# A change to a kernel

A Trainium2 kernel in Tile. Each change is traced through the code before it is run; then its result is given, and at the end why.

## The inputs

From the reference program:

~~~python
D_MODEL = 2048
BATCH = 1
SEQ = 256
DEPTH = 2
N_A_LAYERS = DEPTH // 2
N_B_LAYERS = DEPTH - N_A_LAYERS
EPS = 1e-6
SSM_EXPAND = 2
D_INNER = SSM_EXPAND * D_MODEL
SSM_HEAD_DIM = 64
SSM_HEADS = D_INNER // SSM_HEAD_DIM
SSM_GROUPS = 8
SSM_HEADS_PER_GROUP = SSM_HEADS // SSM_GROUPS
D_STATE = 128
CONV_WIDTH = 4
SSD_CHUNK = 128
D_BC = SSM_GROUPS * D_STATE
D_XBC = D_INNER + 2 * D_BC
D_IN_PROJ = D_INNER + D_XBC + SSM_HEADS
ATT_HEAD_DIM = 128
ATT_HEADS = D_MODEL // ATT_HEAD_DIM
D_ATT = ATT_HEADS * ATT_HEAD_DIM
Q_BLOCK = 128
FFN_MULT_OF = 256
D_FF = -(-8 * D_MODEL // (3 * FFN_MULT_OF)) * FFN_MULT_OF
kernel_name = 'yoco_mamba2_fox_hybrid'
_drawn_inputs = setup_inputs
def setup_inputs(seed: int = 0) -> dict:
    key = jax.random.key(seed)
    ks = jax.random.split(key, 24)
    f32 = jnp.float32
    def nrm(k, shape, scale):
        return jax.random.normal(k, shape, f32) * scale
    def gain(k, shape):
        return 1.0 + 0.02 * jax.random.normal(k, shape, f32)
    x = nrm(ks[0], (BATCH, SEQ, D_MODEL), 1.0)
    a_norm_w = gain(ks[1], (N_A_LAYERS, D_MODEL))
    a_in_proj = nrm(ks[2], (N_A_LAYERS, D_MODEL, D_IN_PROJ), D_MODEL ** -0.5)
    a_conv_w = nrm(ks[3], (N_A_LAYERS, CONV_WIDTH, D_XBC), CONV_WIDTH ** -0.5)
    a_conv_b = nrm(ks[4], (N_A_LAYERS, D_XBC), 0.02)
    dt0 = jnp.exp(jax.random.uniform(ks[5], (N_A_LAYERS, SSM_HEADS), f32, math.log(1e-3), math.log(1e-1)))
    a_dt_bias = dt0 + jnp.log(-jnp.expm1(-dt0))
    a_A_log = jnp.log(jax.random.uniform(ks[6], (N_A_LAYERS, SSM_HEADS), f32, 1.0, 16.0))
    a_D = 1.0 + 0.1 * jax.random.normal(ks[7], (N_A_LAYERS, SSM_HEADS), f32)
    a_gnorm_w = gain(ks[8], (N_A_LAYERS, D_INNER))
    a_out_proj = nrm(ks[9], (N_A_LAYERS, D_INNER, D_MODEL), D_INNER ** -0.5)
    kv_norm_w = gain(ks[10], (D_MODEL,))
    w_kvf = nrm(ks[11], (D_MODEL, 2 * D_ATT + ATT_HEADS), D_MODEL ** -0.5)
    b_f = jax.random.uniform(ks[12], (ATT_HEADS,), f32, 1.0, 4.0)
    k_norm_w = gain(ks[13], (ATT_HEAD_DIM,))
    b_norm_w = gain(ks[14], (N_B_LAYERS, D_MODEL))
    w_q = nrm(ks[15], (N_B_LAYERS, D_MODEL, D_ATT), D_MODEL ** -0.5)
    q_norm_w = gain(ks[16], (N_B_LAYERS, ATT_HEAD_DIM))
    w_o = nrm(ks[17], (N_B_LAYERS, D_ATT, D_MODEL), D_ATT ** -0.5)
    ffn_norm_w = gain(ks[18], (DEPTH, D_MODEL))
    w_gate_up = nrm(ks[19], (DEPTH, D_MODEL, 2 * D_FF), D_MODEL ** -0.5)
    w_down = nrm(ks[20], (DEPTH, D_FF, D_MODEL), D_FF ** -0.5)
    return {'x': x, 'a_norm_w': a_norm_w, 'a_in_proj': a_in_proj, 'a_conv_w': a_conv_w,
            'a_conv_b': a_conv_b, 'a_dt_bias': a_dt_bias, 'a_A_log': a_A_log, 'a_D': a_D,
            'a_gnorm_w': a_gnorm_w, 'a_out_proj': a_out_proj, 'kv_norm_w': kv_norm_w,
            'w_kvf': w_kvf, 'b_f': b_f, 'k_norm_w': k_norm_w, 'b_norm_w': b_norm_w,
            'w_q': w_q, 'q_norm_w': q_norm_w, 'w_o': w_o, 'ffn_norm_w': ffn_norm_w,
            'w_gate_up': w_gate_up, 'w_down': w_down}
def setup_inputs(seed=0):
    import zlib
    import numpy as np
    out = dict(_drawn_inputs(seed))
    spreads = {}
    factors = {'a_gnorm_w': 3.396,
     'kv_norm_w': 8.0,
     'k_norm_w': 8.0,
     'b_norm_w': 8.0,
     'q_norm_w': 8.0,
     'ffn_norm_w': 3.52}
    for name, (base, spread) in spreads.items():
        noise = np.random.default_rng([zlib.crc32(name.encode()), seed]).standard_normal(out[name].shape)
        drawn = base * np.exp(spread * noise) if base else spread * noise
        out[name] = jnp.asarray(drawn.astype(out[name].dtype))
    for name, factor in factors.items():
        out[name] = (out[name] * factor).astype(out[name].dtype)
    return out
~~~

## The kernel

This version passes the check below. Parts that the changes do not touch are left out, as marked.

~~~python
from collections import deque
from contextlib import ExitStack
import concourse.bass as bass
import concourse.tile as tile
from concourse import mybir
from concourse.masks import make_identity, make_upper_triangular
from concourse._compat import with_exitstack
F32 = mybir.dt.float32
F32R = mybir.dt.float32r
AF = mybir.ActivationFunctionType
ALU = mybir.AluOpType
AX = mybir.AxisListType
PSUM = bass.MemoryType.PSUM
DRAM = bass.MemoryType.DRAM
P = 128
T = 256
NT = T // P
DM = 2048
KD = DM // P
NB = 512
DI = 4096
G = 8
NH = 64
HPG = NH // G
HD = 64
DFF = 5632
NFB = DFF // NB
AH = 16
EPS = 1e-6
# ... lines 30 to 41 stand in the diff
C_CW = 114
# ... lines 43 to 92 stand in the diff
        while not (t.evac if evac else t.done):
# ... lines 94 to 100 stand in the diff
class Slot:
    def __init__(self):
        self.tile, self.task = None, None
class Unit:
    def __init__(self, blk, kg, src, width, pieces):
        self.blk, self.kg, self.src, self.width, self.pieces = blk, kg, src, width, pieces
        self.raw = None
class Block:
    def __init__(self, xs, done, fills=None, wcol=None):
        self.xs, self.done, self.fills, self.wcol = xs, done, fills, wcol
        self.units, self.ps, self.task = [], None, None
@with_exitstack
def kernel_body(ctx: ExitStack, tc: tile.TileContext, xT_d, x_d, cols_d, rows_d, wdt_d, win_d,
                     wout_d, gu0_d, dn0_d, wq_d, wk_d, wf_d, wv_d, wo_d, gu1_d, dn1_d, out_d):
    nc = tc.nc
    ctx.enter_context(tc.manual_schedule())
    const = ctx.enter_context(tc.tile_pool(name="const", bufs=1))
    slots = ctx.enter_context(tc.tile_pool(name="slots", bufs=15))
    wraw = ctx.enter_context(tc.tile_pool(name="wraw", bufs=RAW))
    wspl = ctx.enter_context(tc.tile_pool(name="wspl", bufs=SPL))
    work = ctx.enter_context(tc.tile_pool(name="work", bufs=4))
    phase = ctx.enter_context(tc.tile_pool(name="phase", bufs=1))
# ... lines 123 to 130 left out
    def slot(shape, dtype=F32, name="sl"):
        return slots.tile(shape, dtype, tag="slot", name=nm(name))
    def bank(shape):
        return mis.tile(shape, F32, tag="mis", name=nm("mis"))
    def tok(name):
        return work.tile([P, NB], F32, tag="tok", name=nm(name))
    def tiny(width, name):
        return small.tile([P, width], F32, tag=f"{name}{width}", name=nm(name))
    flow = Flow()
    spawn = flow.spawn
    def split_hi(hi, src, scal=None):
        if scal is None:
# ... lines 143 to 145 left out
    def split_lo(hi, lo, src, scal=None):
        if scal is None:
            nc.vector.tensor_tensor(out=lo, in0=src, in1=hi.bitcast(F32), op=ALU.subtract)
        else:
            nc.vector.scalar_tensor_tensor(out=lo, in0=src, scalar=scal, in1=hi.bitcast(F32),
                                           op0=ALU.mult, op1=ALU.subtract)
# ... lines 152 to 157 left out
    table = const.tile([P, 8], F32, name="table")
    nc.vector.memset(table, 0.0)
    nc.scalar.copy(out=table, in_=table)
# ... lines 161 to 172 left out
    h = const.tile([P, NT, DM], F32, name="h")
    def col(i):
        return cols[:, i:i + 1]
    blocks = []
    def wide(xs, src, done, fills=None, wcol=None):
        b = Block(xs, done, fills, wcol)
        for kg in range(len(xs)):
            b.units.append(Unit(b, kg, src[kg].rearrange("p (k n) -> p k n", n=NB), NB, [[0, 1], [2, 3]]))
        blocks.append(b)
    def narrow(xs, src, width, done, wcol=None):
        b = Block(xs, done, None, wcol)
        b.units.append(Unit(b, 0, src, width, [list(range(KT * len(xs)))]))
        blocks.append(b)
    def slot_of(s):
        flow.finish(s.task)
        return s.tile
    def load(u, apart=False, before=None):
        n = sum(len(p) for p in u.pieces)
        u.raw = wraw.tile([P, n, u.width], F32, tag="wraw", name=nm("wraw"))
        for ks in u.pieces if apart else [range(n)]:
            if before is not None:
                before(ks)
# ... lines 195 to 200 stand in the diff
        wcol = u.blk.wcol
        if wcol is None:
            split(hi, lo, raw)
        elif u.width == NB:
            for i, k in enumerate(ks):
                split(hi[:, i, :], lo[:, i, :], raw[:, i, :], col(wcol + u.kg * KT + k))
        else:
            nc.vector.tensor_tensor(out=raw, in0=raw, in1=cols[:, wcol:wcol + n].unsqueeze(2).to_broadcast([P, n, u.width]),
                                    op=ALU.mult)
            split(hi, lo, raw)
        return hi, lo
    def stream(pre_load, pre_split):
        pieces = [(u, ks) for b in blocks for u in b.units for ks in u.pieces]
        units = [u for b in blocks for u in b.units]
        parts = {}
        loaded = [0]
        def load_to(n):
            while loaded[0] < min(n, len(units)):
                i = loaded[0]
                if i in pre_load:
                    pre_load[i]()
                load(units[i], i < 2, load_x0 if i == 0 else None)
                loaded[0] += 1
        def split_to(n):
            for i in range(len(parts), min(n, len(pieces))):
                u, ks = pieces[i]
                if i in pre_split:
                    pre_split[i]()
                parts[i] = split_piece(u, ks)
                if ks is u.pieces[-1]:
                    load_to(units.index(u) + 1 + RAW)
        load_to(RAW)
        split_to(SPL - 1)
        held = deque()
        for i, (u, ks) in enumerate(pieces):
            b = u.blk
            nk = KT * len(b.xs)
            split_to(i + SPL)
            hi, lo = parts[i]
            if u.width < NB:
                psT = bank([u.width, T])
                for k in ks:
                    s = slot_of(b.xs[k // KT])
                    xh, xl = s[:, 0, k % KT, :], s[:, 1, k % KT, :]
# ... lines 245 to 250 stand in the diff
                held.append(b)
                if len(held) > 2:
                    flow.finish(held.popleft().task, evac=True)
                b.ps = [acc.tile([P, u.width], F32, tag="acc", name=nm("acc")) for _ in range(NT)]
            last = u is b.units[-1] and ks is u.pieces[-1]
            order = [(j, t) for j in range(len(ks)) for t in range(NT)]
            if last:
                order = [(j, t) for t in range(NT) for j in range(len(ks))]
            for n, (j, t) in enumerate(order):
                k = u.kg * KT + ks[j]
                s = slot_of(b.xs[k // KT])
                xh = s[:, 0, k % KT, t * P:(t + 1) * P]
                xl = s[:, 1, k % KT, t * P:(t + 1) * P]
                nc.tensor.matmul(b.ps[t], lhsT=xh, rhs=hi[:, j, :], start=k == 0, stop=False)
# ... lines 265 to 270 stand in the diff
                if b.fills is not None:
                    b.fills.task = b.task
        for q in (flow.urgent, flow.mid, flow.lazy):
            while q:
                flow.finish(q[-1])
                q.popleft()
    def rsqrt_of(ss, n, width):
        ms = tiny(width, "ms")
        nc.vector.tensor_scalar(out=ms, in0=ss, scalar1=1.0 / n, scalar2=EPS, op0=ALU.mult, op1=ALU.add)
        r = tiny(width, "rs")
        nc.gpsimd.tensor_tensor(out=r, in0=ms, in1=mhalf[:, :width], op=ALU.pow)
        return r
    def sumsq(src, out1):
        nc.scalar.activation(tok("junk"), src, AF.Square, accum_out=out1)
    def to_slot(dst, src, wcol):
        s = dst.tile = slot([P, 2, KT, T], F32R, "xT")
        for half in range(2):
            ps = bank([P, 2, T])
# ... lines 289 to 298 stand in the diff
                    split_hi(s[:, 0, k, :], ps[:, f, :], col(wcol + k))
# ... lines 300 to 306 stand in the diff
    def softplus(v, n):
        tmp = tok("sp")
# ... lines 309 to 331 stand in the diff
        r = [None]
        def done(j):
            def run(ps):
# ... lines 335 to 347 stand in the diff
                    r[0] = rsqrt_of(tot, DM, NT)
            return run
        for j in range(4):
            wide(xs, w_d[j], done(j), nxt[j])
        return nxt, r
    def ffn_up(xs, r, gu_d):
        acts = [Slot() for _ in range(NFB)]
        sg = {}
        def gate(nb):
            def run(ps):
                sg[nb] = []
                for t in range(NT):
# ... lines 360 to 366 stand in the diff
                s = sg[nb]
# ... lines 368 to 376 stand in the diff
            wide(xs, gu_d[2 * nb], gate(nb))
            wide(xs, gu_d[2 * nb + 1], up(nb), acts[nb])
        return acts
    ssm = phase.tile([P, 8, NH], F32, tag="c2", name="ssm")
    dt, a_t, acum = ssm[:, 0:2, :], ssm[:, 2:4, :], ssm[:, 4:6, :]
    aneg, ea = ssm[:, 6, :], ssm[:, 7, :]
    acT_d = dram.tile([NH, T], F32, name="acT_d")
    rstd = const.tile([P, NT], F32, name="rstd")
    xs1 = [Slot() for _ in range(4)]
    xraw = [None] * 4
    def load_x(kg):
        if kg % 2 == 0:
            xraw[kg] = slot([P, 2, KT, T], F32, "xraw")
            xraw[kg + 1] = xraw[kg]
        if kg > 0:
            nc.sync.dma_start(out=xraw[kg][:, kg % 2], in_=xT_d[:, kg * KT:(kg + 1) * KT, :])
    def load_x0(ks):
        nc.sync.dma_start(out=xraw[0][:, 0, ks[0]:ks[-1] + 1], in_=xT_d[:, ks[0]:ks[-1] + 1, :])
    def split_x(kg):
        def run():
# ... lines 397 to 415 stand in the diff
                nc.tensor.matmul(ps[:, t, :], lhsT=red[:, a, t * P:(t + 1) * P], rhs=ones[:, 0:2],
                                 start=a == 0, stop=a == 1)
# ... lines 418 to 424 stand in the diff
    def dt_done(psT):
        ps = yield from turn(psT, NH)
        for t in range(NT):
# ... lines 428 to 473 stand in the diff
            for f in range(2):
# ... lines 475 to 497 stand in the diff
        def run(ps):
# ... lines 499 to 516 stand in the diff
    ssd_task = [None] * G
    def x_done(g):
        def run(ps):
            if g % 2 == 0:
                xs_pair[g // 2] = slot([P, 2, NT, NB], F32, "xs")
            xf = slot([P, 4, T], F32, "xf")
            yield from conv_block(ps, 4 * g, xf)
            spawn(x_back(g, xf), flow.mid)
# ... lines 525 to 538 stand in the diff
    def per_head(ap):
        return ap.unsqueeze(2).to_broadcast([P, HPG, HD])
    def ssd(g):
        hs = slice(g * HPG, (g + 1) * HPG)
        bt, ct = bc[0][:, g], bc[1][:, g]
# ... lines 544 to 631 stand in the diff
            nc.sync.dma_start(out=h[:, t], in_=x_v[:, t])
    for i in range(2):
        wide(xs1, win_d[i], bc_done(i))
    narrow(xs1, wdt_d, NH, dt_done)
    for i in range(2, 4):
        wide(xs1, win_d[i], bc_done(i))
    for g in range(G):
        wide(xs1, win_d[4 + g], x_done(g))
    for g in range(G):
        wide(xs1, win_d[12 + g], z_done(g))
    xs2, r2 = out_stage(ys, wout_d, C_F0)
    act0 = ffn_up(xs2, r2, gu0_d)
    xsq, r3 = out_stage(act0, dn0_d, None)
    qT, kT, cub, oT = [None] * 2, [None] * 2, [None] * 2, [Slot() for _ in range(4)]
    at = {}
    def qk_done(j, wc, dst):
        def run(ps):
            if dst is qT and j == 0:
                r3sq = at["r3sq"] = phase.tile([P, NT], F32, tag="r3sq", name="r3sq")
                nc.vector.tensor_tensor(out=r3sq, in0=r3[0], in1=r3[0], op=ALU.mult)
                at["r3"] = phase.tile([P, NT], F32, tag="r3", name="r3")
                nc.vector.tensor_copy(out=at["r3"], in_=r3[0])
            if j % 2 == 0:
                dst[j // 2] = slot([P, 8, T], F32, "qkT")
            rr, r3sq = at["r3"], at["r3sq"]
            sqs = []
            for t in range(NT):
# ... lines 659 to 691 stand in the diff
        return run
    def f_done(psT):
        ps = yield from turn(psT, AH)
        lf = phase.tile([P, NT, AH], F32, tag="lf", name="lf")
        cum = at["cum"] = phase.tile([P, NT, AH], F32, tag="cum", name="cum")
        for t in range(NT):
# ... lines 698 to 710 stand in the diff
        nc.tensor.matmul(pcu[:, 1, :], lhsT=triu, rhs=lf[:, 1, :], start=False, stop=True)
        pcT = bank([P, T])
# ... lines 713 to 719 stand in the diff
        cuT_d = dram.tile([AH, T], F32, name="cuT_d")
        nc.gpsimd.dma_start(out=cuT_d, in_=cuT[:AH, :T])
# ... lines 722 to 732 stand in the diff
        heads = (h0, h0 + 1)
        cm = {hh: at["cm"][:, hh % 2] for hh in heads}
        pl, mx, sm = {}, {}, {}
        for hh in heads:
            q, k, cb = qT[hh // 8][:, hh % 8], kT[hh // 8][:, hh % 8], cub[hh // 8][:, hh % 8]
            nc.vector.scalar_tensor_tensor(out=cm[hh][:, 0:P], in0=cb[:, 0:P], scalar=cum[:, 0, hh:hh + 1],
                                           in1=amask[:, 1, :], op0=ALU.subtract, op1=ALU.subtract)
            nc.vector.scalar_tensor_tensor(out=cm[hh][:, P:3 * P], in0=cb, scalar=cum[:, 1, hh:hh + 1],
                                           in1=amask.rearrange("p a s -> p (a s)"), op0=ALU.subtract, op1=ALU.subtract)
# ... lines 742 to 791 stand in the diff
            nc.tensor.matmul(po[:, 0:P], lhsT=vs[0], rhs=pT[:, 0, :], start=True, stop=True)
            nc.tensor.matmul(po[:, P:T], lhsT=vs[0], rhs=pT[:, 1, :], start=True, stop=False)
# ... lines 794 to 802 stand in the diff
        wide(xsq, wq_d[j], qk_done(j, C_QW, qT), wcol=C_BN)
    narrow(xsq, wf_d, AH, f_done, C_KV)
    for kind, j in ("k0", "v0", "k1", "v1", "k2", "k3", "v2", "v3"):
        j = int(j)
        if kind == "k":
            wide(xsq, wk_d[j], qk_done(j, C_KW, kT), wcol=C_KV)
        else:
            wide(xsq, wv_d[j], v_done(j), wcol=C_KV)
    xs4, r4 = out_stage(oT, wo_d, C_F1)
    act1 = ffn_up(xs4, r4, gu1_d)
    out_v = out_d.rearrange("(t p) d -> p t d", p=P)
    def final(j):
        def run(ps):
            cs = slice(j * NB, (j + 1) * NB)
# ... lines 817 to 823 stand in the diff
    pre_load = {i: (lambda i=i: load_x(i)) for i in range(4)}
    pre_load[5] = late_loads
    pre_load[12] = load_h
    pre_split = {0: lambda: flow.advance(split_x(0)), 1: lambda: flow.advance(xs1[0].task),
# ... lines 828 to 834 stand in the diff
        nc.tensor.matmul(warm, lhsT=ident, rhs=ident, start=True, stop=True)
    stream(pre_load, pre_split)
def _blocks(w):
    import numpy as np
    k, n = w.shape
    w = w.reshape(k // 512, KT, P, n // NB, NB)
    return np.ascontiguousarray(w.transpose(3, 0, 2, 1, 4)).reshape(n // NB, k // 512, P, KT * NB)
def _narrow(w):
    import numpy as np
    k, n = w.shape
    return np.ascontiguousarray(w.reshape(k // P, P, n).transpose(1, 0, 2))
def _cols(v):
    return v.reshape(-1, P).T
def _layout(i):
    import numpy as np
    i = {k: np.asarray(v) for k, v in i.items()}
    x = i["x"][0]
    w_in = i["a_in_proj"][0]
    z, xx, b, c, dtw = np.split(w_in, [DI, 2 * DI, 2 * DI + 1024, 2 * DI + 2048], axis=1)
    cw = np.concatenate([i["a_conv_w"][0], i["a_conv_b"]], axis=0)
    cw = cw.reshape(5, 48, P).transpose(2, 1, 0).reshape(P, 240)
    cols = np.concatenate([_cols(i["a_norm_w"][0]), _cols(i["ffn_norm_w"][0]), _cols(i["kv_norm_w"]),
# ... lines 857 to 881 left out
def kernel(**inputs):
# ... lines 883 to 885 left out
    from concourse import mybir as _mybir
    from concourse.bass_utils import run_bass_kernel_spmd as _run
    nc = _bacc.Bacc("TRN2", target_bir_lowering=False, num_devices=1, dynamic_dma_scratch_size=4096)
    arrays, args = {}, []
    for name, a in _layout(inputs).items():
        a = _np.ascontiguousarray(a)
        arrays[f"in_{name}_dram"] = a
        args.append(nc.dram_tensor(f"in_{name}_dram", a.shape, _mybir.dt.from_np(a.dtype), kind="ExternalInput").ap())
    args.append(nc.dram_tensor("out_0_dram", (T, DM), _mybir.dt.float32, kind="ExternalOutput").ap())
# ... lines 895 to 898 left out
~~~

## The check

Each version is built for the chip and then run in the instruction-level simulator with its race detector on. The run must end, and the outputs must be finite and agree with the reference within bounds. A version can fail by a data race, a semaphore race, a deadlock, NaN or inf, wrong values, a read of memory that it has not written, or a refusal by the build. The simulator fills memory that was never written with NaN and refuses most reads of bytes that still belong to an earlier tile. Tile gives a tile its slot at its first write; tiles of one tag take their slots in the order in which the code first writes them, while other ready work may be reordered; a deadlock over slots is found when the kernel is built.

## Change 1, to the kernel above

~~~diff
--- before.py
+++ after.py
@@ -30,12 +30,12 @@
 SCALE = 128.0 ** -0.5
 BIG = 1e30
 KT = 4
-WARM = 11
+WARM = 9
 RAW = 3
 SPL = 4
-RATE_V = 0.72
-RATE_A = 0.85
-SAVED = 4
+LAT = 0.3
+STEP = 1.3
+AHEAD = (3.0, 2.5, 2.0)
 C_AN, C_F0, C_KV, C_BN, C_F1 = 0, 16, 32, 48, 64
 C_GN = 80
 C_QW, C_KW = 112, 113
@@ -43,50 +43,73 @@
 NCOLS = C_CW + 48 * 5
 R_DTB, R_AL, R_D, R_BF = 0, 64, 128, 192
 NROWS = 208
-class Lag(int):
-    pass
-class Work(tuple):
-    pass
+class Do(tuple):
+    def __add__(self, other):
+        return Do(tuple(self) + tuple(other))
+def E(us):
+    return Do((("E", us, None),))
+def V(us):
+    return Do((("V", us, None),))
+def A(us, table=None):
+    return Do((("A", us, table),))
+def Q(us):
+    return Do((("Q", us, None),))
+EXP, SILU = "exp", "silu"
+SYNC = object()
 EVAC = object()
 class Task:
-    def __init__(self, gen, queue):
-        self.gen, self.queue = gen, queue
-        self.done, self.evac, self.wake, self.on = False, False, 0, None
+    def __init__(self, gen, queue, ready=0.0):
+        self.gen, self.queue, self.ready = gen, queue, ready
+        self.done, self.evac, self.sync, self.on = False, False, False, None
 class Flow:
     def __init__(self):
         self.urgent, self.mid, self.lazy = deque(), deque(), deque()
-        self.now, self.vector, self.scalar = 0, 0.0, 0.0
+        self.at = {"E": 0.0, "A": 0.0, "V": 0.0, "Q": 0.0}
+        self.table, self.current = None, None
     def spawn(self, gen, queue=None):
         q = self.urgent if queue is None else queue
-        t = Task(gen, q)
+        t = Task(gen, q, max(self.at["E"], self.current.ready if self.current else 0.0) + LAT)
         q.append(t)
         return t
+    def work(self, eng, us, ready=0.0, table=None):
+        if table is not None and table != self.table:
+            self.table = table
+            us += 1.3
+        self.at[eng] = max(self.at[eng], ready) + us
+        return self.at[eng]
     def advance(self, t):
+        outer, self.current = self.current, t
+        t.sync = False
         try:
             v = next(t.gen)
+            if isinstance(v, Task):
+                t.on = v
+            elif v is SYNC:
+                t.sync = True
+            elif v is EVAC:
+                t.evac = True
+            else:
+                for eng, us, table in v:
+                    t.ready = self.work(eng, us, t.ready, table) + LAT
         except StopIteration:
             t.done = t.evac = True
-            return
-        if isinstance(v, Task):
-            t.on = v
-        elif isinstance(v, Lag):
-            t.wake = self.now + v
-        elif v is EVAC:
-            t.evac = True
-        else:
-            self.vector -= v[0]
-            self.scalar -= v[1]
+        self.current = outer
+    def waits(self, t):
+        if t.on is not None and t.on.done:
+            t.ready = max(t.ready, t.on.ready)
+            t.on = None
+        return t.on is not None
     def pump(self):
-        self.now += 1
-        self.vector = min(self.vector + RATE_V, SAVED * RATE_V)
-        self.scalar = min(self.scalar + RATE_A, SAVED * RATE_A)
-        for q in (self.urgent, self.mid, self.lazy):
-            while q and self.vector > 0 and self.scalar > 0:
+        for q, ahead in ((self.urgent, AHEAD[0]), (self.mid, AHEAD[1]), (self.lazy, AHEAD[2])):
+            while q:
                 t = q[0]
+                now = self.at["E"]
                 if t.done:
                     q.popleft()
-                elif t.wake > self.now or (t.on is not None and not t.on.done):
+                elif self.waits(t) or t.ready > now + (0.0 if t.sync else ahead):
                     break
+                elif max(self.at["A"], self.at["V"]) > now + ahead:
+                    return
                 else:
                     self.advance(t)
     def finish(self, t, evac=False):
@@ -94,7 +117,7 @@
             first = t.queue[0]
             if first.done:
                 t.queue.popleft()
-            elif first.on is not None and not first.on.done:
+            elif self.waits(first):
                 self.finish(first.on)
             else:
                 self.advance(first)
@@ -195,6 +218,8 @@
             nc.sync.dma_start(out=u.raw[:, ks[0]:ks[-1] + 1, :], in_=u.src[:, ks[0]:ks[-1] + 1, :])
     def split_piece(u, ks):
         n = len(ks)
+        us = n * u.width / 1024
+        flow.work("V", 1.14 * us, flow.work("A", 0.95 * us, flow.at["E"]) + LAT)
         hi = wspl.tile([P, n, u.width], F32R, tag="whi", name=nm("whi"))
         lo = wspl.tile([P, n, u.width], F32R, tag="wlo", name=nm("wlo"))
         raw = u.raw[:, ks[0]:ks[0] + n, :]
@@ -245,6 +270,7 @@
                     nc.tensor.matmul(psT, lhsT=hi[:, k, :], rhs=xh, start=k == 0, stop=False)
                     nc.tensor.matmul(psT, lhsT=lo[:, k, :], rhs=xh, start=False, stop=False)
                     nc.tensor.matmul(psT, lhsT=hi[:, k, :], rhs=xl, start=False, stop=k == nk - 1)
+                flow.work("E", 0.33 * len(ks))
                 b.task = spawn(b.done(psT))
                 continue
             if b.ps is None:
@@ -265,6 +291,7 @@
                 nc.tensor.matmul(b.ps[t], lhsT=xh, rhs=lo[:, j, :], start=False, stop=False)
                 nc.tensor.matmul(b.ps[t], lhsT=xl, rhs=hi[:, j, :], start=False, stop=k == nk - 1)
                 if n % 2 == 1:
+                    flow.work("E", STEP)
                     flow.pump()
             if last:
                 b.task = spawn(b.done(b.ps))
@@ -289,10 +316,10 @@
             for f in range(2):
                 for t in range(NT):
                     nc.tensor.transpose(ps[:, f, t * P:(t + 1) * P], src(t, 2 * half + f), ident)
-            yield Work((0.1, 0.1))
+            yield E(0.43)
             if wcol is None:
                 split(s[:, 0, 2 * half:2 * half + 2, :], s[:, 1, 2 * half:2 * half + 2, :], ps)
-                yield Work((0.6, 0.5))
+                yield A(0.48) + V(0.6)
             else:
                 for f in range(2):
                     k = 2 * half + f
@@ -300,7 +327,7 @@
                 for f in range(2):
                     k = 2 * half + f
                     split_lo(s[:, 0, k, :], s[:, 1, k, :], ps[:, f, :], col(wcol + k))
-                yield Work((0.75, 0.8))
+                yield A(0.72) + V(0.8)
     def h_slot(dst, j, wcol):
         yield from to_slot(dst, lambda t, f: h[:, t, (4 * j + f) * P:(4 * j + f + 1) * P],
                            None if wcol is None else wcol + 4 * j)
@@ -309,23 +336,23 @@
         av, u, z, z2 = (tmp[:, i * P:i * P + n] for i in range(4))
         nc.vector.scalar_tensor_tensor(out=av, in0=v, scalar=-1.0, in1=v, op0=ALU.mult, op1=ALU.max)
         nc.scalar.activation(u, av, AF.Exp, scale=-1.0)
-        yield Lag(1)
+        yield V(0.15) + A(0.15, EXP)
         nc.vector.tensor_scalar(out=av, in0=u, scalar1=2.0, scalar2=None, op0=ALU.add)
         nc.vector.reciprocal(out=av, in_=av)
         nc.vector.tensor_tensor(out=z, in0=u, in1=av, op=ALU.mult)
         nc.vector.tensor_tensor(out=z2, in0=z, in1=z, op=ALU.mult)
-        yield Work((1.0, 0))
+        yield V(1.0)
         q = av
         m = 8
         nc.vector.tensor_scalar(out=q, in0=z2, scalar1=1.0 / (2 * m + 1), scalar2=None, op0=ALU.mult)
         for k in range(m - 1, 0, -1):
             nc.vector.scalar_tensor_tensor(out=q, in0=q, scalar=1.0 / (2 * k + 1), in1=z2, op0=ALU.add, op1=ALU.mult)
             if k % 3 == 0:
-                yield Work((0.6, 0))
+                yield V(0.6)
         nc.vector.scalar_tensor_tensor(out=q, in0=q, scalar=1.0, in1=z, op0=ALU.add, op1=ALU.mult)
         nc.vector.tensor_scalar(out=v, in0=v, scalar1=0.0, scalar2=None, op0=ALU.max)
         nc.vector.scalar_tensor_tensor(out=v, in0=q, scalar=2.0, in1=v, op0=ALU.mult, op1=ALU.add)
-        yield Work((0.6, 0))
+        yield V(0.6)
     def out_stage(xs, w_d, wcol):
         ss = const.tile([P, NT, 4], F32, name=nm("ss"))
         nxt = [Slot() for _ in range(4)]
@@ -335,13 +362,13 @@
                 for t in range(NT):
                     hb = h[:, t, j * NB:(j + 1) * NB]
                     nc.vector.tensor_tensor(out=hb, in0=hb, in1=ps[t], op=ALU.add)
-                    yield Work((0.6, 0))
+                    yield V(0.6)
                 yield EVAC
+                yield SYNC
+                yield from h_slot(nxt[j], j, wcol)
                 for t in range(NT):
                     sumsq(h[:, t, j * NB:(j + 1) * NB], ss[:, t, j:j + 1])
-                    yield Work((0, 0.6))
-                yield Lag(2)
-                yield from h_slot(nxt[j], j, wcol)
+                    yield A(0.6)
                 if j == 3:
                     tot = tiny(NT, "tot")
                     nc.vector.tensor_reduce(out=tot, in_=ss, axis=AX.X, op=ALU.add)
@@ -360,7 +387,7 @@
                     s = tok("sg")
                     nc.scalar.activation(s, ps[t], AF.Silu, scale=r[0][:, t:t + 1])
                     sg[nb].append(s)
-                    yield Work((0, 0.6))
+                    yield A(0.6, SILU)
             return run
         def up(nb):
             def run(ps):
@@ -368,9 +395,9 @@
                 for t in range(NT):
                     nc.vector.scalar_tensor_tensor(out=s[t], in0=ps[t], scalar=r[0][:, t:t + 1], in1=s[t],
                                                    op0=ALU.mult, op1=ALU.mult)
-                    yield Work((0.66, 0))
+                    yield V(0.66)
                 yield EVAC
-                yield Lag(2)
+                yield SYNC
                 yield from to_slot(acts[nb], lambda t, f: s[t][:, f * P:(f + 1) * P], None)
             return run
         for nb in range(NFB):
@@ -397,19 +424,19 @@
             s = xs1[kg].tile = slot([P, 2, KT, T], F32R, "xT")
             for k in range(KT):
                 split(s[:, 0, k, :], s[:, 1, k, :], xraw[kg][:, kg % 2, k, :], col(C_AN + kg * KT + k))
-                yield Work((0.33, 0.4))
+                yield A(0.4) + V(0.4)
         xs1[kg].task = spawn(run())
         return xs1[kg].task
     def stats():
         sq = [slot([P, 2, KT, T], F32, "sq") for _ in range(2)]
         for kg in range(4):
             nc.scalar.activation(sq[kg // 2][:, kg % 2], xraw[kg][:, kg % 2], AF.Square)
-            yield Work((0, 0.9))
+            yield A(0.95)
         red = tok("red").rearrange("p (a t) -> p a t", t=T)
         for a in range(2):
             nc.vector.tensor_reduce(out=red[:, a], in_=sq[a].rearrange("p g k t -> p t (g k)"), axis=AX.X, op=ALU.add)
-            yield Work((2.2, 0))
-        yield Lag(2)
+            yield V(2.2)
+        yield SYNC
         ps = bank([P, NT, 2])
         for t in range(NT):
             for a in range(2):
@@ -418,7 +445,7 @@
         ms = tiny(NT, "ms")
         nc.vector.tensor_scalar(out=ms, in0=ps[:, :, 0], scalar1=1.0 / DM, scalar2=EPS, op0=ALU.mult, op1=ALU.add)
         nc.gpsimd.tensor_tensor(out=rstd, in0=ms, in1=mhalf[:, :NT], op=ALU.pow)
-        yield Lag(2)
+        yield E(0.5) + V(0.1) + Q(0.96)
     def late_loads():
         nc.sync.dma_start(out=rows, in_=rows_d.partition_broadcast(P))
     x_v = x_d.rearrange("(t p) d -> p t d", p=P)
@@ -428,46 +455,47 @@
             nc.vector.scalar_tensor_tensor(out=dt[:, t], in0=ps[:, t], scalar=rstd[:, t:t + 1],
                                            in1=rows[:, R_DTB:R_DTB + NH], op0=ALU.mult, op1=ALU.add)
         spawn(decay(), flow.mid)
-        yield Work((0.3, 0))
+        yield V(0.3)
     def turn(psT, n):
         raw = tok("nar")
         nc.scalar.copy(out=raw[:n, :T], in_=psT)
+        yield A(0.3)
         yield EVAC
-        yield Lag(2)
+        yield SYNC
         ps = bank([P, NT, n])
         for t in range(NT):
             nc.tensor.transpose(ps[:, t, :], raw[:n, t * P:(t + 1) * P], ident[:n, :n])
-        yield Work((0.1, 0.1))
+        yield E(0.2)
         return ps
     def decay():
         yield from softplus(dt.rearrange("p t h -> p (t h)"), NT * NH)
         nc.scalar.activation(aneg, rows[:, R_AL:R_AL + NH], AF.Exp)
         for t in range(NT):
             nc.vector.scalar_tensor_tensor(out=a_t[:, t], in0=dt[:, t], scalar=-1.0, in1=aneg, op0=ALU.mult, op1=ALU.mult)
-        yield Work((0.3, 0.2))
-        yield Lag(4)
+        yield A(0.15, EXP) + V(0.3)
+        yield SYNC
         psa = bank([P, NT, NH])
         for t in range(NT):
             nc.tensor.matmul(psa[:, t, :], lhsT=triu, rhs=a_t[:, t, :], start=True, stop=True)
         psT = bank([P, T])
         for t in range(NT):
             nc.tensor.matmul(psT[:NH, t * P:(t + 1) * P], lhsT=a_t[:, t, :], rhs=triu, start=True, stop=True)
-        yield Work((0.1, 0.1))
+        yield E(0.6)
         nc.scalar.copy(out=acum, in_=psa)
         nc.scalar.activation(ea, acum[:, 1, :], AF.Exp)
         acT = tok("acT")
         nc.scalar.copy(out=acT[:NH, :T], in_=psT[:NH, :])
         nc.gpsimd.dma_start(out=acT_d, in_=acT[:NH, :T])
-        yield Work((0, 0.9))
+        yield A(0.9, EXP)
     def conv_block(ps, blk0, dst):
         u = []
         for t in range(NT):
             ut = tok("u")
             nc.scalar.activation(ut, ps[t], AF.Copy, scale=rstd[:, t:t + 1])
             u.append(ut)
-            yield Work((0, 0.6))
+            yield A(0.57)
         yield EVAC
-        yield Lag(2)
+        yield SYNC
         pt = [None, None]
         for half in range(2):
             pt[half] = bank([P, 2, T])
@@ -475,23 +503,23 @@
                 for t in range(NT):
                     nc.tensor.transpose(pt[half][:, f, t * P:(t + 1) * P],
                                         u[t][:, (2 * half + f) * P:(2 * half + f + 1) * P], ident)
-            yield Work((0.1, 0.1))
+            yield E(0.43)
         for f in range(2):
             for half in range(2):
                 i = 2 * half + f
                 w = C_CW + 5 * (blk0 + i)
                 nc.scalar.activation(dst[:, i, :], pt[half][:, f, :], AF.Identity, scale=col(w + 3), bias=col(w + 4))
-            yield Work((0, 0.9))
+            yield A(0.9)
             for s in (1, 2, 3):
                 for half in range(2):
                     i = 2 * half + f
                     w = C_CW + 5 * (blk0 + i)
                     nc.vector.scalar_tensor_tensor(out=dst[:, i, s:], in0=pt[half][:, f, :T - s], scalar=col(w + 3 - s),
                                                    in1=dst[:, i, s:], op0=ALU.mult, op1=ALU.add)
-                yield Work((0.7, 0))
-            yield Lag(1)
+                yield V(0.7)
         nc.scalar.activation(dst, dst, AF.Silu)
-        yield Work((0, 1.6))
+        yield A(0.95, SILU)
+    stat = []
     bc = [None] * 2
     btok = phase.tile([P, G, P], F32, tag="c4", name="btok")
     def bc_done(i):
@@ -499,18 +527,19 @@
             if i % 2 == 0:
                 bc[i // 2] = slot([P, G, T], F32, "bc")
             dst = bc[i // 2][:, 4 * (i % 2):4 * (i % 2) + 4, :]
+            yield stat[0]
             yield from conv_block(ps, 32 + 4 * i, dst)
             if i < 2:
                 spawn(to_btok(i, dst), flow.mid)
         return run
     def to_btok(i, dst):
-        yield Lag(5)
+        yield SYNC
         pb = bank([P, 4, P])
         for f in range(4):
             nc.tensor.transpose(pb[:, f, :], dst[:, f, 0:P], ident)
-        yield Work((0.1, 0.1))
+        yield E(0.43)
         nc.scalar.copy(out=btok[:, 4 * i:4 * i + 4, :], in_=pb)
-        yield Work((0, 0.5))
+        yield A(0.5)
     xs_pair = [None] * 4
     def xs_of(g):
         return xs_pair[g // 2][:, g % 2]
@@ -525,14 +554,14 @@
         return run
     def x_back(g, xf):
         xg = xs_of(g)
-        yield Lag(5)
+        yield SYNC
         for t in range(NT):
             pt = bank([P, 4, P])
             for f in range(4):
                 nc.tensor.transpose(pt[:, f, :], xf[:, f, t * P:(t + 1) * P], ident)
-            yield Work((0.1, 0.1))
+            yield E(0.43)
             nc.scalar.copy(out=xg[:, t], in_=pt.rearrange("p f q -> p (f q)"))
-            yield Work((0, 0.5))
+            yield A(0.5)
         ssd_task[g] = spawn(ssd(g), flow.lazy)
     def by_head(ap):
         return ap.rearrange("p (h d) -> p h d", d=HD)
@@ -544,88 +573,92 @@
         xg = xs_of(g)
         e = slot([P, HPG, T], F32, "e")
         nc.gpsimd.dma_start(out=e, in_=acT_d[hs, :].partition_broadcast(P))
+        loaded = flow.at["E"] + 7.0
         x2 = slot([P, 3, NB], F32, "x2")
-        for c in range(NT):
-            nc.vector.tensor_tensor(out=by_head(x2[:, c]), in0=by_head(xg[:, c]), in1=per_head(dt[:, c, hs]), op=ALU.mult)
-            yield Work((0.6, 0))
         pc = bank([P, NT, P])
         for c in range(NT):
             nc.tensor.matmul(pc[:, c, :], lhsT=bt[:, c * P:(c + 1) * P], rhs=ct[:, c * P:(c + 1) * P],
                              start=True, stop=True)
+        yield E(0.43)
+        for c in range(NT):
+            nc.vector.tensor_tensor(out=by_head(x2[:, c]), in0=by_head(xg[:, c]), in1=per_head(dt[:, c, hs]), op=ALU.mult)
+            yield V(0.6)
         for c in range(NT):
             nc.vector.tensor_tensor(out=by_head(xg[:, c]), in0=by_head(xg[:, c]),
                                     in1=per_head(rows[:, R_D + g * HPG:R_D + (g + 1) * HPG]), op=ALU.mult)
-            yield Work((0.6, 0))
+            yield V(0.6)
         cbm = phase.tile([P, NT, P], F32, tag="c15", name=nm("cbm"), bufs=4)
         nc.vector.tensor_tensor(out=cbm, in0=pc, in1=triu.unsqueeze(1).to_broadcast([P, NT, P]), op=ALU.mult)
-        yield Work((0.4, 0))
+        yield V(0.33)
+        flow.current.ready = max(flow.current.ready, loaded)
+        yield SYNC
         for k in range(0, HPG, 2):
             for i in (k, k + 1):
                 for c in range(NT):
                     ec = e[:, i, c * P:(c + 1) * P]
                     nc.vector.tensor_scalar(out=ec, in0=ec, scalar1=acum[:, c, g * HPG + i:g * HPG + i + 1], scalar2=0.0,
                                             op0=ALU.subtract, op1=ALU.min)
-            yield Work((0.6, 0))
+            yield V(0.8)
         nc.scalar.activation(e, e, AF.Exp)
-        yield Work((0, 3.1))
-        yield Lag(2)
+        yield A(1.8, EXP)
         nc.vector.tensor_tensor(out=by_head(x2[:, 2]), in0=by_head(x2[:, 0]), in1=per_head(e[:, :, P - 1]), op=ALU.mult)
-        yield Work((0.6, 0))
+        yield V(0.6)
         for c in range(NT):
             for k in range(0, HPG, 4):
                 ec = e[:, k:k + 4, c * P:(c + 1) * P]
                 nc.vector.tensor_tensor(out=ec, in0=ec, in1=cbm[:, c, :].unsqueeze(1).to_broadcast([P, 4, P]), op=ALU.mult)
-                yield Work((0.6, 0))
-        yield Lag(2)
+                yield V(0.6)
+        yield SYNC
         pst = bank([P, NB])
         nc.tensor.matmul(pst, lhsT=btok[:, g, :], rhs=x2[:, 2], start=True, stop=True)
-        yield Work((0.1, 0.1))
+        yield E(0.85)
         nc.scalar.copy(out=x2[:, 2], in_=pst)
-        yield Work((0, 0.5))
-        yield Lag(2)
+        yield A(0.48)
         for c in range(NT):
             py = bank([P, NB])
             for k in range(HPG):
                 nc.tensor.matmul(py[:, k * HD:(k + 1) * HD], lhsT=e[:, k, c * P:(c + 1) * P], rhs=x2[:, c, k * HD:(k + 1) * HD],
                                  start=True, stop=True)
-            yield Work((0.1, 0.1))
+            yield E(1.7)
             nc.vector.tensor_tensor(out=xg[:, c], in0=xg[:, c], in1=py, op=ALU.add)
-            yield Work((0.6, 0))
+            yield V(0.6)
         po = bank([P, NB])
         nc.tensor.matmul(po, lhsT=ct[:, P:T], rhs=x2[:, 2], start=True, stop=True)
-        yield Work((0.1, 0.1))
-        yo = tok("yo")
+        yield E(0.85)
+        yo = x2[:, 0]
         nc.vector.tensor_tensor(out=by_head(yo), in0=by_head(po), in1=per_head(ea[:, hs]), op=ALU.mult)
-        yield Work((0.6, 0))
+        yield V(0.6)
         nc.vector.tensor_tensor(out=xg[:, 1], in0=xg[:, 1], in1=yo, op=ALU.add)
-        yield Work((0.6, 0))
+        yield V(0.6)
     ys = [Slot() for _ in range(G)]
     def z_done(g):
         def run(ps):
+            if g >= 2:
+                yield ys[g - 2].task
             zs = []
             for t in range(NT):
                 z = tok("zs")
                 nc.scalar.activation(z, ps[t], AF.Silu, scale=rstd[:, t:t + 1])
                 zs.append(z)
-                yield Work((0, 0.6))
+                yield A(0.57, SILU)
             ys[g].task = spawn(gate_y(g, zs), flow.mid)
         return run
     def gate_y(g, zs):
-        yield ssd_task[g]
+        yield ssd_task[g if g < 5 else G - 1]
         xg = xs_of(g)
         ssg = tiny(NT, "ssg")
         for t in range(NT):
             nc.vector.tensor_tensor(out=xg[:, t], in0=xg[:, t], in1=zs[t], op=ALU.mult)
-            yield Work((0.6, 0))
+            yield V(0.6)
         for t in range(NT):
             nc.scalar.activation(zs[t], xg[:, t], AF.Square, accum_out=ssg[:, t:t + 1])
-            yield Work((0, 0.6))
+            yield A(0.6)
         rg = rsqrt_of(ssg, NB, NT)
-        yield Lag(1)
+        yield V(0.08) + Q(0.96)
         for t in range(NT):
             nc.scalar.activation(xg[:, t], xg[:, t], AF.Copy, scale=rg[:, t:t + 1])
-            yield Work((0, 0.6))
-        yield Lag(4)
+            yield A(0.6)
+        yield SYNC
         yield from to_slot(ys[g], lambda t, f: xg[:, t, f * P:(f + 1) * P], C_GN + 4 * g)
     def load_h():
         for t in range(NT):
@@ -659,33 +692,32 @@
                 sq = tok("sq")
                 nc.scalar.activation(sq, ps[t], AF.Square)
                 sqs.append(sq)
-                yield Work((0, 0.5))
+                yield A(0.48)
             rs = []
             for t in range(NT):
                 s4 = tiny(4, "s")
                 nc.vector.tensor_reduce(out=s4, in_=sqs[t].rearrange("p (h d) -> p h d", d=P), axis=AX.X, op=ALU.add)
                 nc.vector.tensor_scalar(out=s4, in0=s4, scalar1=r3sq[:, t:t + 1], scalar2=None, op0=ALU.mult)
                 rs.append(rsqrt_of(s4, P, 4))
-                yield Work((0.75, 0))
-            yield Lag(1)
+                yield V(0.85) + Q(0.96)
             for t in range(NT):
                 nc.vector.tensor_scalar(out=rs[t], in0=rs[t], scalar1=rr[:, t:t + 1], scalar2=None, op0=ALU.mult)
                 nc.vector.tensor_tensor(out=sqs[t].rearrange("p (h d) -> p h d", d=P),
                                         in0=ps[t].rearrange("p (h d) -> p h d", d=P),
                                         in1=rs[t].unsqueeze(2).to_broadcast([P, 4, P]), op=ALU.mult)
-                yield Work((0.7, 0))
+                yield V(0.75)
             yield EVAC
-            yield Lag(2)
+            yield SYNC
             for t in range(NT):
                 pt = bank([P, 4, P])
                 for f in range(4):
                     nc.tensor.transpose(pt[:, f, :], sqs[t][:, f * P:(f + 1) * P], ident)
-                yield Work((0.1, 0.1))
+                yield E(0.43)
                 nc.scalar.activation(dst[j // 2][:, 4 * (j % 2):4 * (j % 2) + 4, t * P:(t + 1) * P], pt, AF.Copy,
                                      scale=col(wc))
-                yield Work((0, 0.6))
+                yield A(0.57)
             if dst is kT:
-                at["k", j].done = True
+                at["k", j].done, at["k", j].ready = True, flow.current.ready
             if dst is kT and j == 0:
                 for i in (0, 2):
                     at["sm", i] = spawn(softmax(i), flow.lazy)
@@ -698,13 +730,13 @@
             nc.vector.scalar_tensor_tensor(out=lf[:, t], in0=ps[:, t], scalar=at["r3"][:, t:t + 1], in1=rows[:, R_BF:R_BF + AH],
                                            op0=ALU.mult, op1=ALU.add)
         spawn(gates(lf, cum), flow.mid)
-        yield Work((0.2, 0))
+        yield V(0.2)
     def gates(lf, cum):
         nlf = lf.rearrange("p t h -> p (t h)")
         nc.vector.tensor_scalar(out=nlf, in0=nlf, scalar1=-1.0, scalar2=None, op0=ALU.mult)
         yield from softplus(nlf, NT * AH)
         nc.vector.tensor_scalar(out=nlf, in0=nlf, scalar1=-1.0, scalar2=None, op0=ALU.mult)
-        yield Lag(4)
+        yield SYNC
         pcu = bank([P, NT, AH])
         nc.tensor.matmul(pcu[:, 0, :], lhsT=triu, rhs=lf[:, 0, :], start=True, stop=True)
         nc.tensor.matmul(pcu[:, 1, :], lhsT=ones, rhs=lf[:, 0, :], start=True, stop=False)
@@ -713,7 +745,7 @@
         nc.tensor.matmul(pcT[:AH, 0:P], lhsT=lf[:, 0, :], rhs=triu, start=True, stop=True)
         nc.tensor.matmul(pcT[:AH, P:T], lhsT=lf[:, 0, :], rhs=ones, start=True, stop=False)
         nc.tensor.matmul(pcT[:AH, P:T], lhsT=lf[:, 1, :], rhs=triu, start=False, stop=True)
-        yield Work((0.1, 0.1))
+        yield E(0.5)
         nc.scalar.copy(out=cum, in_=pcu)
         cuT = tok("cuT")
         nc.scalar.copy(out=cuT[:AH, :T], in_=pcT[:AH, :])
@@ -722,11 +754,11 @@
         for i in range(2):
             cub[i] = slot([P, 8, T], F32, "cub")
             nc.gpsimd.dma_start(out=cub[i], in_=cuT_d[8 * i:8 * i + 8, :].partition_broadcast(P))
-        yield Work((0, 0.5))
+        yield A(0.5)
     PARTS = ((0, slice(0, P)), (1, slice(P, 3 * P)))
     def softmax(h0):
         yield at["k", h0 // 4]
-        yield Lag(2)
+        yield SYNC
         cum = at["cum"]
         if h0 == 0:
             at["cm"] = phase.tile([P, 2, 3 * P], F32, tag="c4", name="cm")
@@ -742,50 +774,48 @@
             pl[hh] = bank([P, 3 * P])
             nc.tensor.matmul(pl[hh][:, 0:P], lhsT=q[:, 0:P], rhs=k[:, 0:P], start=True, stop=True)
             nc.tensor.matmul(pl[hh][:, P:3 * P], lhsT=q[:, P:T], rhs=k, start=True, stop=True)
-            yield Work((0.6, 0))
+            yield V(0.6) + E(0.65)
         for hh in heads:
             nc.vector.scalar_tensor_tensor(out=cm[hh], in0=pl[hh], scalar=SCALE, in1=cm[hh], op0=ALU.mult, op1=ALU.subtract)
             mx[hh], sm[hh] = tiny(2, "mx"), tiny(2, "sm")
             for b, sl in PARTS:
                 nc.vector.tensor_reduce(out=mx[hh][:, b:b + 1], in_=cm[hh][:, sl], axis=AX.X, op=ALU.max, negate=True)
-            yield Work((1.0, 0))
+            yield V(1.0)
             for b, sl in PARTS:
                 nc.scalar.activation(cm[hh][:, sl], cm[hh][:, sl], AF.Exp, bias=mx[hh][:, b:b + 1],
                                      accum_out=sm[hh][:, b:b + 1])
-            yield Work((0, 0.65))
-        yield Lag(1)
+            yield A(0.65, EXP)
         for hh in heads:
             nc.vector.reciprocal(out=sm[hh], in_=sm[hh])
             for b, sl in PARTS:
                 nc.vector.tensor_scalar(out=cm[hh][:, sl], in0=cm[hh][:, sl], scalar1=sm[hh][:, b:b + 1], scalar2=None,
                                         op0=ALU.mult)
-            yield Work((0.55, 0))
-        yield Lag(3)
+            yield V(0.55)
+        yield SYNC
         pp = {}
         for hh in heads:
             pp[hh] = bank([P, 3, P])
             for i in range(3):
                 nc.tensor.transpose(pp[hh][:, i, :], cm[hh][:, i * P:(i + 1) * P], ident)
-            yield Work((0.1, 0.1))
+            yield E(0.32)
             at["pT", hh] = phase.tile([P, 3, P], F32, tag="c15", name=nm("pT"), bufs=4)
             nc.scalar.copy(out=at["pT", hh], in_=pp[hh])
-            yield Work((0, 0.4))
+            yield A(0.37)
     def v_done(j):
         def run(ps):
             v = slot([P, NT, NB], F32, "v")
             for t in range(NT):
                 nc.scalar.activation(v[:, t], ps[t], AF.Copy, scale=at["r3"][:, t:t + 1])
-                yield Work((0, 0.6))
+                yield A(0.57)
             oT[j].task = spawn(values(j, v), flow.mid)
         return run
     def values(j, v):
         s = oT[j].tile = slot([P, 2, KT, T], F32R, "oT")
-        yield Lag(3)
+        yield SYNC
         for i in range(4):
             hh = 4 * j + i
-            if not at["sm", hh - hh % 2].done:
-                yield at["sm", hh - hh % 2]
-                yield Lag(3)
+            yield at["sm", hh - hh % 2]
+            yield SYNC
             pT = at["pT", hh]
             po = bank([P, T])
             vs = [v[:, t, i * P:(i + 1) * P] for t in range(NT)]
@@ -794,9 +824,9 @@
             nc.tensor.matmul(po[:, P:T], lhsT=vs[1], rhs=pT[:, 2, :], start=False, stop=True)
             if hh % 2 == 1 and hh + 3 < AH:
                 at["sm", hh + 3] = spawn(softmax(hh + 3), flow.lazy)
-            yield Work((0.1, 0.1))
+            yield E(0.64)
             split(s[:, 0, i, :], s[:, 1, i, :], po)
-            yield Work((0.33, 0.4))
+            yield A(0.4) + V(0.4)
     for j in range(4):
         at["k", j] = Task(None, None)
     for j in range(4):
@@ -817,7 +847,7 @@
             for t in range(NT):
                 nc.vector.tensor_tensor(out=h[:, t, cs], in0=h[:, t, cs], in1=ps[t], op=ALU.add)
                 nc.sync.dma_start(out=out_v[:, t, cs], in_=h[:, t, cs])
-                yield Work((0.6, 0))
+                yield V(0.6)
         return run
     for j in range(4):
         wide(act1, dn1_d[j], final(j))
@@ -828,7 +858,7 @@
                  2: lambda: flow.finish(xs1[0].task)}
     for i in range(1, 4):
         pre_split[2 * i + 1] = lambda i=i: flow.finish(split_x(i))
-    pre_split[8] = lambda: spawn(stats())
+    pre_split[8] = lambda: stat.append(spawn(stats()))
     blocks[0].units[0].pieces = [[0], [1], [2, 3]]
     warm = bank([P, P])
     for _ in range(WARM):
~~~

### Trace

1. Inventory, in diff order.
 - Constants: `WARM` 11→9. The rates give way to `LAT`, `STEP`, `AHEAD`.
 - `Do`, `E/V/A/Q`, `SYNC`, `Task.ready`: a time model decides in which order Python emits code.
 - `split_piece` and `stream`: `flow.work` bookkeeping only.
 - `to_slot`, `softplus`, `turn`, `decay`, `conv_block`, `x_back`: yields only.
 - `out_stage`: `sumsq` moves behind `h_slot`.
 - `bc_done`: `yield stat[0]`; `pre_split[8]` fills `stat`.
 - `ssd`: the `pc` matmuls move ahead of the `x2` products; `yo` becomes `x2[:, 0]` instead of a "tok" tile.
 - `z_done` waits for `ys[g - 2].task`; `gate_y` waits for `ssd_task[g if g < 5 else G - 1]`.
 - `qk_done`, `softmax`, `values`: yields, `at["k", j].ready`, an unconditional `yield at["sm", ...]`.

2. Does the new Python run? `A(0.48) + V(0.6)` gives a `Do` of two triples, and `for eng, us, table in v` unpacks them. `advance` sets `self.current` before `next`, so `flow.current.ready` in `ssd` and `qk_done` is a task's. Every printed generator yields a `Do`, a `Task`, `SYNC` or `EVAC`; no printed `Lag` or `Work` remains. `Task(None, None)` keeps `ready=0.0`. No crash found.

3. Can `pump` spin? Each pass pops, breaks, returns or advances a finite generator. `now` is read again each time, so an `E` charge only moves the limit. It ends.

4. `stat[0]` must exist when `bc_done(0)` starts. Block 0 has pieces 3+2+2+2 = 9, indices 0 to 8. `split_to(i + SPL)` at i=5 reaches piece 8 and calls `stat.append(spawn(stats()))`. `bc_done(0)` is spawned only after piece 8 is multiplied. Both sit in `urgent`, stats first, so `rstd` is written before `conv_block` reads it.

5. `r[0]` with `sumsq` moved: `done(3)` still runs all `sumsq` before `tensor_reduce(out=tot, in_=ss...)`, and `gate(0)` stands behind it in `urgent`. Columns j=0..2 of `ss` come from earlier tasks of the same queue. All of `ss` is written before it is reduced.

6. `yo = x2[:, 0]`. Earlier readers of `x2[:, 0]`: the product into `x2[:, 2]` and the eight `py` matmuls of c=0, all emitted before. The write is a WAR that Tile tracks. The new operand is fp32 SBUF on VectorE with `po` as the only PSUM tensor input: legal. `xg[:, 1]` then adds two SBUF tiles on all partitions, same start quadrant.

7. "tok" has 4 slots; would a fifth be first-written while four still have unemitted readers? At the z stage `z_done(g)` writes two, held until the Square calls of `gate_y(g)`. First trips g=0,1: four live. g=2 waits for `ys[0].task`, so two are released; g=7 waits for `gate_y(5)`. `ssd` no longer takes one, which is what four live zs tiles require. `x_done(7)` precedes `z_done(0)` in `urgent`; `decay` precedes `x_back(0)` in `mid`. The out-stage junk tile comes only after `slot_of(ys[7])` has finished every `gate_y`. In the conv stage: u 2 plus softplus or acT 1. In attention: sqs 2 plus 1. The peak is 4.

8. Is `ys[g - 2].task` or `ssd_task[7]` ever `None` when yielded? `z_done(g-2)` ended earlier in the FIFO and set the first. `x_back(7)` is in `mid` before any `gate_y` and sets the second. Circular wait? `gate_y(5)` → `ssd(7)` → lazy tasks, none of which wait on z. `finish` follows `first.on` down and ends.

9. `slot_of(ys[7])` calls `flow.finish` on a task that `z_done(7)` must already have created. At out block 0, `held` forces `z_done(6)` complete; `z_done(7)` waits for `gate_y(5)`. The kg=5 units call `slot_of(ys[5])`, and kg 5 and 6 give about 16 more pumps. By the model's charges VectorE needs about 9.1 for splits, 4.2 for conv and 11.3 for ssd per x block against some 42 µs of `STEP`, so the queues should not lag that far. This is an estimate, not a proof.

10. "slot" has 15. Z stage with ssd running: xT 4, bc 2, xs 4, e and x2 2 = 12. `gate_y(0)` 13, `(1)` 14 then pair 0 frees 13, `(2)` 14, `(3)` 15 then 14, `(4)` 15. `(5)` waits for `ssd_task[7]`, so bc, e and x2 leave (11), giving 12; the last two reach 13 at most. That explains the constant 5. In the x stage 12 leave three for `xf`, freed by `x_back`; step 9's slack keeps its backlog small. FFN: xs 4 + acts 11 = 15. Attention at most: xsq 4, qT 2, kT 2, cub 2, v 4, oT 1 = 15, and `oT[1]` follows release of v0. Fits.

11. The "mis" count stands on a left-out line. With acc at most 4 banks (current and previous block), 4 of the 8 remain. Peak: conv `pt` 2, `x_back` 1, ssd 1 = 4. `pc` is held longer, but it is that lazy task's only bank until `cbm` reads it. Attention: softmax `pl` 2, `po` 1, `qk` 1 = 4. `decay` 2 + conv 2 = 4, with no ssd spawned yet. No growth.

12. `softmax(0)` reads `cub`, made in `gates`. `gates` is spawned before block k0's 32 pumps, and `softmax(0)` only after k0's task; about 42 µs against some 6 µs of work. `at["sm", hh - hh % 2]` exists: 0 and 2 from k0, 4 from hh=1 and so on. A finished one is cleared by `waits`. The "c15" pT tiles: pair 4,5 is spawned after the `po` matmuls of hh=1, so four suffice.

13. Removed lags carried no semaphore: they only shifted emission, and Tile orders every tile access, including `acT_d` and `cuT_d`. `sumsq` reads `h` long before the next stage adds to it. Values are unaltered.

14. Weighing: no certain fault. The remaining exposure is a slot deadlock or a missing task if emission lags more than estimated. The riskiest access is the fifth "tok" writer in `z_done`, closed by `yield ys[g - 2].task` together with `yo = x2[:, 0]`. The forecast is a pass.

Verdict before the run: it passes the check (chance of passing: 84 in 100).

### Result

The version passed the check.

## Why change 1 passed

A near version deadlocked:

~~~text
DeadlockException: Deadlock detected!
Tile wraw_565_3552 (needed by I-3553, InstDMACopy from kernel.py::218) is waiting for a slot of tag 'wraw' of pool 'wraw' (bufs=3); all of that tag's slots are held by wraw_541_3411, wraw_546_3445, wraw_551_3482.
Tile yo_562_3545 (needed by I-3546, InstTensorTensor from kernel.py::629) is waiting for a slot of tag 'tok' of pool 'work' (bufs=4); all of that tag's slots are held by zs_529_3328, zs_530_3330, zs_554_3492, zs_555_3494.
If the tiles on a line above must be live at the same time, raise bufs= for their tag or give some of them another tag.
  line 923, in kernel: with _tile.TileContext(nc) as tc:
~~~

From that version to this one:

~~~diff
--- before.py
+++ after.py
@@ -626,5 +626,5 @@
         nc.tensor.matmul(po, lhsT=ct[:, P:T], rhs=x2[:, 2], start=True, stop=True)
         yield E(0.85)
-        yo = tok("yo")
+        yo = x2[:, 0]
         nc.vector.tensor_tensor(out=by_head(yo), in0=by_head(po), in1=per_head(ea[:, hs]), op=ALU.mult)
         yield V(0.6)
@@ -634,4 +634,6 @@
     def z_done(g):
         def run(ps):
+            if g >= 2:
+                yield ys[g - 2].task
             zs = []
             for t in range(NT):
@@ -643,5 +645,5 @@
         return run
     def gate_y(g, zs):
-        yield ssd_task[g]
+        yield ssd_task[g if g < 5 else G - 1]
         xg = xs_of(g)
         ssg = tiny(NT, "ssg")
~~~

The tightest place is tag "tok" in the z stage: `bufs=4`, two zs tiles per `z_done(g)`, held until the Square calls of `gate_y(g)`, which write into them last, which is emitted only after an `ssd` task. Deciding rule, from the code and the message: if four held tiles have readers behind `ssd`, `ssd` must need no fifth slot, and no third zs pair may be written first.

The near version broke this. Its message names `yo_562_3545` waiting for "tok", all four slots held by zs_529_3328, zs_530_3330, zs_554_3492 and zs_555_3494: two pairs. Likely their gates wait for the very `ssd` whose `yo` needs a slot. The waiting wraw tile is likely a knock-on, since the message does not give that link.

`yo = x2[:, 0]` takes the fifth demand away; its last earlier readers, the c=0 `py` matmuls, are already emitted. `yield ys[g - 2].task` keeps the third pair unwritten until an earlier pair has been read. The third edit makes `gate_y` wait for `ssd_task[G - 1]` from g=5 on; by the count in step 10 it serves tag "slot", not "tok". None of the three edits was run alone. The kernel before change 1 also had `tok("yo")`; there no line forbade the pile-up, so likely its different emission pacing let `ssd` finish sooner.

On a chip. No chip run of this version is shown, and a pass in the simulator leaves that open.

The trace in hindsight. The forecast was right. Step 7 decided it: four live zs tiles, `ssd` taking none, `z_done(2)` held by `ys[0].task`.

Step 9 is false in "kg 5 and 6 give about 16 more pumps": a unit has two pieces of two pumps, so 8. It is false in "some 42 µs of `STEP`" per x block: 16 pumps times 1.3 is 20.8. Against its own VectorE sum of about 24.6 that gives no slack until the side tasks' `E` charges are added.

Step 12 is false in "32 pumps" and "about 42 µs": 16 and 20.8. It is also false in saying that `gates` is spawned before those pumps: the narrow block ends in `continue` without a `flow.pump()`, so `f_done`, which spawns `gates`, is first advanced during block k0.

Step 11 rested on left-out pool lines. The pass settles the lag and slot doubts of steps 9, 10 and 14 for this build.

To carry over. When a change alters the order in which generator tasks emit code, count for each shared tag the tiles whose readers wait behind another task, and check that together with the slots of the same tag that this task takes they fit in its `bufs`.
